# A change to a kernel

A Trainium2 kernel in raw Bass. Each change is traced through the code before it is run; then its result is given, and at the end why.

## The inputs

From the reference program:

~~~python
D_MODEL = 1024
BATCH = 1
SEQ = 128
DEPTH = 2
DEC_BATCH = 1
DEC_SEQ = 256
PAST_LEN = 128
GRID_W = 64
EPS = 1e-6
ROPE_BASE = 10000.0
N_EVEN = (DEPTH + 1) // 2
N_ODD = DEPTH // 2
DA_HEADS = 4
DA_DIM = 64
DA_WIDTH = DA_HEADS * 2 * DA_DIM
Q_BLOCK = 128
GLA_HEADS = 4
GLA_DK = 64
GLA_DV = 128
GLA_WIDTH = GLA_HEADS * GLA_DV
GLA_GATE_RANK = 16
GLA_TAU = 16.0
GLA_CHUNK = 64
MIX_WIDTH = DA_WIDTH + GLA_WIDTH
IN0_WIDTHS = (2 * DA_HEADS * DA_DIM, 2 * DA_HEADS * DA_DIM, DA_HEADS * 2 * DA_DIM,
              GLA_HEADS * GLA_DK, GLA_HEADS * GLA_DK, GLA_HEADS * GLA_DV, GLA_HEADS * GLA_DV,
              2 * GLA_GATE_RANK)
IN0_WIDTH = sum(IN0_WIDTHS)
S5_GROUP_CH = 16
S5_GROUPS = D_MODEL // S5_GROUP_CH
S5_P = 64
PEER_HEADS = 8
PEER_NKEYS = 128
PEER_N = PEER_NKEYS * PEER_NKEYS
PEER_QDIM = 256
PEER_TOPK = 16
PEER_TOKEN_BLOCK = 128
kernel_name = "hybrid_diffusion_prefix_step"
F32 = jnp.float32
~~~

The reference program's inputs, by name, type and shape:

~~~text
x_prompt: float32 [1, 128, 1024]
x_sample: float32 [1, 256, 1024]
cache_da_k: float32 [1, 1, 128, 8, 64]
cache_da_v: float32 [1, 1, 128, 4, 128]
state_gla: float32 [1, 1, 2, 4, 64, 128]
state_s5: float32 [1, 1, 2, 64, 64, 2]
c: float32 [1, 1024]
c_ctx: float32 [1024]
ada_w: float32 [2, 1024, 6144]
ada_b: float32 [2, 6144]
norm_g: float32 [2, 2, 1024]
final_norm_g: float32 [1024]
mix0_w_in: float32 [1, 1024, 3104]
mix0_w_out: float32 [1, 1024, 1024]
da_lam: float32 [1, 4, 64]
da_subln_g: float32 [1, 128]
gla_gate_up: float32 [1, 2, 16, 256]
gla_gate_bias: float32 [1, 2, 256]
gla_norm_g: float32 [1, 128]
s5_w_in: float32 [1, 1024, 1024]
s5_a_re: float32 [1, 2, 64, 64]
s5_a_im: float32 [1, 2, 64, 64]
s5_log_dt: float32 [1, 2, 64]
s5_b_re: float32 [1, 2, 64, 64, 16]
s5_b_im: float32 [1, 2, 64, 64, 16]
s5_c_re: float32 [1, 2, 64, 16, 64]
s5_c_im: float32 [1, 2, 64, 16, 64]
s5_d: float32 [1, 1024]
s5_w_out: float32 [1, 1024, 2048]
peer_w_query: float32 [2, 1024, 2048]
peer_sub_keys: float32 [2, 8, 2, 128, 128]
peer_u: float32 [2, 16384, 1024]
peer_v: float32 [2, 16384, 1024]
~~~

## The kernel

This version passes the check below. Parts that the changes do not touch are left out, as marked.

~~~python
import math
from contextlib import ExitStack
import numpy as np
import concourse.bass as bass
from concourse import mybir
from concourse.alu_op_type import AluOpType as ALU
ACT = mybir.ActivationFunctionType
F32 = mybir.dt.float32
F32R = mybir.dt.float32r
F16 = mybir.dt.float16
I32 = mybir.dt.int32
U32 = mybir.dt.uint32
X_AXIS = mybir.AxisListType.X
P = 128
D = 1024
KC = D // P
T = 384
TP = 128
# ... lines 19 to 21 left out
HEADS = 4
CHUNK = 64
# ... lines 24 to 26 left out
NKEYS = 128
NEG = -3.0e38
GATE_SCALE = 1024.0
MODS = 6 * KC
# ... lines 31 to 40 stand in the diff
    r = np.zeros((P, P), np.float32)
    for d in range(P):
        if d % 32 < 16:
# ... lines 44 to 46 left out
    c[:, C_ROT:C_ROT + P] = r.T
    c[:, C_IOTA:C_IOTA + P] = np.arange(P)
# ... lines 49 to 66 left out
        self.nc, self.sems, self.name, self.mem = nc, sems, name, ExitStack()
# ... lines 68 to 71 left out
    def sb(self, name, shape, dt=F32):
        return self.mem.enter_context(self.nc.sbuf_tensor(f"{self.name}_{name}", shape, dt))
    def ps(self, name, shape):
        return self.mem.enter_context(self.nc.psum_tensor(f"{self.name}_{name}", shape, F32))
    def sem(self, name):
        return self.sems.new(f"{self.name}_{name}")
# ... lines 78 to 88 left out
    def __init__(self, eng, sem, base=0):
        self.eng, self.sem, self.base, self.n = eng, sem, base, 0
    def done(self, ins):
        self.n += 1
        ins.then_inc(self.sem, 1)
        return ins
    def settle(self):
        self.eng.wait_ge(self.sem, self.base + self.n)
def r32(ap):
    return ap.bitcast(F32R)
def hi_part(nc, out, x):
    return nc.vector.tensor_copy(r32(out), x)
def lo_part(nc, out, x, hi):
    return nc.vector.tensor_tensor(r32(out), x, hi, ALU.subtract)
def modulation(nc, sems, cx, d):
    NW = 3
    N = 2 * 12
    with Stage(nc, sems, "mod") as s:
# ... lines 107 to 110 left out
        acc, tr = s.ps("acc", [P, NW, 512]), s.ps("tr", [P, NW, 512])
        small, loaded = s.sem("small"), [s.sem(f"w{i}_loaded") for i in range(NW)]
        sig, silu = s.sem("sigmoid"), s.sem("silu")
        summed, copied, turned, stored = s.sem("summed"), s.sem("copied"), s.sem("turned"), s.sem("stored")
        own, cleared = s.sem("dve"), s.sem("rows_cleared")
        with nc.Block() as block:
# ... lines 117 to 123 stand in the diff
                sp.dma_start(cx.finalg[:], d["final_g"]).then_inc(small, 16)
                with sp.Fori(0, N // NW) as i:
                    for u in range(NW):
                        sp.wait_ge(summed, i * NW + u + 1)
                        sp.dma_start(w[:, u], d["ada_w"][bass.ds(i * NW + u, 1)].rearrange("a p k n -> p (a k) n")).then_inc(loaded[u], 16)
            @block.tensor
            def _(pe):
                pe.sem_inc(summed, NW)
                pe.sem_inc(turned, NW)
                pe.wait_ge(silu, 1)
                with pe.Fori(0, N // NW) as i:
                    for u in range(NW):
                        pe.wait_ge(loaded[u], i * 16 + 16)
                        pe.wait_ge(copied, i * NW + u + 1)
                        for k in range(KC):
                            mm = pe.matmul(acc[0:2, u, :], sg[:, k, :], w[:, u, k, :], start=k == 0, stop=k == KC - 1)
# ... lines 140 to 147 left out
            def _(act):
# ... lines 149 to 152 left out
                with act.Fori(0, N // NW) as i:
                    for u in range(NW):
                        act.wait_ge(summed, i * NW + u + 1 + NW)
                        act.wait_ge(turned, i * NW + u + 1)
                        nc.scalar.activation(row[0:2, u], acc[0:2, u, :], ACT.Copy).then_inc(copied, 1)
            @block.vector
            def _(dve):
                dve.sem_inc(stored, NW)
                st = Steps(dve, own)
# ... lines 162 to 167 stand in the diff
                    for u in range(NW):
                        dve.wait_ge(turned, i * NW + u + 1 + NW)
                        nc.vector.tensor_copy(cx.modT[:, bass.ds((i * NW + u) * 4, 4), :],
                                              tr[:, u].rearrange("p (b c) -> p b c", b=4)[:, :, 0:2]).then_inc(stored, 1)
                dve.wait_ge(stored, N + NW)
                m = cx.modT[:]
                st.done(nc.vector.tensor_tensor(m, m, bias[:].rearrange("p l j -> p (l j)").unsqueeze(2).to_broadcast([P, 2 * MODS, 2]), ALU.add))
# ... lines 175 to 183 left out
def norm(nc, sems, cx, name, hi, lo, layer=0, which=0, m=None, gate=None, final=None):
# ... lines 185 to 187 left out
        ready, squared, summed, rooted, own, stored = (s.sem(x) for x in ("x_ready", "squared", "summed", "rooted", "dve", "stored"))
        with nc.Block() as block:
            @block.tensor
            def _(pe):
                for k in range(KC):
                    pe.wait_ge(squared, k + 1)
                    mm = pe.matmul(ss[:], cx.ones[:], sq[:, k], start=k == 0, stop=k == KC - 1)
                mm.then_inc(summed, 1)
            @block.scalar
            def _(act):
                for k in range(KC):
                    act.wait_ge(ready, k + 1)
                    nc.scalar.activation(sq[:, k], cx.x[:, k], ACT.Square).then_inc(squared, 1)
                act.wait_ge(summed, 1)
                nc.scalar.activation(root[:], ss[:], ACT.Sqrt, bias=cx.eps[:, 0:1], scale=1.0 / D).then_inc(rooted, 1)
# ... lines 203 to 235 left out
                def _(sp):
                    sp.wait_ge(stored, KC)
                    sp.dma_start(final, h[:]).then_inc(ready, 16)
                    sp.wait_ge(ready, KC + 16)
def linear(nc, sems, name, w_dram, n, hi, lo, out):
    NW = 3 if n % 3 == 0 else 4
    with Stage(nc, sems, name) as s:
        w, wh, wl = (s.sb(x, [P, NW, KC, P]) for x in ("w", "wh", "wl"))
        acc = s.ps("acc", [P, NW, 512])
        loaded = [s.sem(f"w{i}_loaded") for i in range(NW)]
        masked, split, summed, copied = (s.sem(x) for x in ("masked", "split", "summed", "copied"))
        with nc.Block() as block:
            @block.sync
            def _(sp):
                with sp.Fori(0, n // NW) as i:
                    for u in range(NW):
                        sp.wait_ge(split, i * NW + u + 1)
                        sp.dma_start(w[:, u], w_dram[bass.ds(i * NW + u, 1)].rearrange("a p k m -> p (a k) m")).then_inc(loaded[u], 16)
# ... lines 254 to 264 left out
            def _(pe):
                pe.sem_inc(summed, NW)
                with pe.Fori(0, n // NW) as i:
                    for u in range(NW):
                        pe.wait_ge(split, i * NW + u + 1 + NW)
                        pe.wait_ge(copied, i * NW + u + 1)
                        for k in range(KC):
# ... lines 272 to 274 left out
                            mm = pe.matmul(o, r32(wl[:, u, k]), r32(hi[:, k]), start=False, stop=k == KC - 1)
                        mm.then_inc(summed, 1)
            @block.scalar
            def _(act):
                act.sem_inc(copied, NW)
                with act.Fori(0, n // NW) as i:
                    for u in range(NW):
                        act.wait_ge(summed, i * NW + u + 1 + NW)
                        nc.scalar.activation(out[:, bass.ds(i * NW + u, 1)].rearrange("p a t -> p (a t)"), acc[:, u, 0:T], ACT.Copy).then_inc(copied, 1)
def values(nc, sems, cx, d, hi, lo, v):
    with Stage(nc, sems, "val") as s:
# ... lines 286 to 296 stand in the diff
                    dve.wait_ge(loaded[j], 16)
                    hi_part(nc, wh[:, j], w[:, j]).then_inc(masked, 1)
                    dve.wait_ge(masked, j + 1)
                    lo_part(nc, wl[:, j], w[:, j], wh[:, j]).then_inc(split, 1)
            @block.tensor
            def _(pe):
                for j in range(2):
                    pe.wait_ge(split, j + 1)
                    for t in range(NT):
                        o, cols = acc[:, 3 * j + t, :], slice(t * P, (t + 1) * P)
                        for k in range(KC):
                            pe.matmul(o, r32(hi[:, k, cols]), r32(wh[:, j, k]), start=k == 0, stop=False)
                            pe.matmul(o, r32(hi[:, k, cols]), r32(wl[:, j, k]), start=False, stop=False)
                            mm = pe.matmul(o, r32(lo[:, k, cols]), r32(wh[:, j, k]), start=False, stop=k == KC - 1)
                        mm.then_inc(summed, 1)
            @block.scalar
            def _(act):
                for j in range(2):
                    for t in range(NT):
                        act.wait_ge(summed, 3 * j + t + 1)
                        nc.scalar.activation(v[:, t, j, :], acc[:, 3 * j + t, :], ACT.Copy)
def rope(nc, sems, cx, y):
    LS = T - TP
    with Stage(nc, sems, "rope") as s:
        rot = s.ps("rot", [P, 4, 512])
        a, b = s.sb("a", [P, 4, LS]), s.sb("b", [P, 4, LS])
        turned, own = s.sem("turned"), s.sem("dve")
        with nc.Block() as block:
            @block.tensor
            def _(pe):
# ... lines 327 to 339 stand in the diff
    SC = 64 ** -0.5
    LAM0 = 0.8 - 0.6 * math.exp(-0.3 * 0)
    items = [(h, q) for h in range(HEADS) for q in range(NT)]
    nk = [P if q == 0 else T for _, q in items]
    with Stage(nc, sems, "att") as s:
# ... lines 345 to 347 left out
        mx, nm, den, rd, rl = (s.sb(n, [P, 2, 2]) for n in ("mx", "nm", "den", "rd", "rl"))
        e, a, tt, at = s.sb("e", [P, 2, 2, T]), s.sb("a", [P, 2, T]), s.sb("tt", [P, 2, T]), s.sb("at", [P, 2, T])
        kn = s.sb("kn", [P, HEADS, P])
        sc, tr, ob = s.ps("sc", [P, 2, 2, 512]), s.ps("tr", [P, 2, 512]), s.ps("ob", [P, 2, 512])
        loaded, out = s.sem("caches_loaded"), s.sem("k_v_stored")
        lexp, own = s.sem("lam_exp"), s.sem("dve")
        scored, maxed, expd, mixed, turned, tcopied, attended, ocopied = (
            s.sem(x) for x in ("scored", "maxed", "exp", "mixed", "turned", "turned_copied", "attended", "o_copied"))
# ... lines 356 to 358 left out
            def _(sp):
                sp.dma_start(lp[:], d["da_lam"]).then_inc(loaded, 16)
                sp.dma_start(ck[:], d["cache_k"]).then_inc(loaded, 16)
                sp.dma_start(cv[:], d["cache_v"]).then_inc(loaded, 16)
                sp.dma_start(d["new_v"], v[:, 0, 0, :]).then_inc(out, 16)
                sp.wait_ge(kcopied, 1)
                sp.dma_start(d["new_k"], kn[:]).then_inc(out, 16)
                sp.wait_ge(out, 32)
# ... lines 367 to 463 left out
def head_norm(nc, sems, cx, name, o, g_dram, factor, hi, lo, r=None):
# ... lines 465 to 468 left out
        loaded, squared, summed, rooted, gated, own = (s.sem(x) for x in ("g_loaded", "squared", "summed", "rooted", "gated", "dve"))
        with nc.Block() as block:
            @block.sync
            def _(sp):
                sp.dma_start(g[:], g_dram).then_inc(loaded, 16)
            @block.scalar
            def _(act):
                nc.scalar.activation(sq[:], o[:], ACT.Square).then_inc(squared, 1)
                if r is not None:
                    nc.scalar.activation(sg[:], r, ACT.Sigmoid).then_inc(gated, 1)
                for h in range(HEADS):
                    act.wait_ge(summed, h + 1)
                    nc.scalar.activation(root[:, h], ss[:, h, 0:T], ACT.Sqrt, bias=cx.eps[:, 0:1], scale=1.0 / P).then_inc(rooted, 1)
            @block.tensor
            def _(pe):
                pe.wait_ge(squared, 1)
                for h in range(HEADS):
                    pe.matmul(ss[:, h, 0:T], cx.ones[:], sq[:, h], start=True, stop=True).then_inc(summed, 1)
# ... lines 487 to 505 left out
def gla(nc, sems, cx, d, y, v, o):
    QG, KG, LOW = 8, 10, 16
    X = 4
    with Stage(nc, sems, "gla") as s:
# ... lines 510 to 514 left out
        S = s.sb("S", [P, X, NCH, P])
# ... lines 516 to 519 left out
        loaded, gated, biased, own = s.sem("loaded"), s.sem("gates"), s.sem("biased"), s.sem("dve")
        logs, cums, ends, decays = s.sem("act"), s.sem("cumsum"), s.sem("ends"), s.sem("decays")
        keyed, turned, tcopied, updated, folded = (s.sem(x) for x in ("k_end", "k_turned", "k_copied", "kv", "state"))
        scored, masked, outed, ocopied, stored = (s.sem(x) for x in ("scored", "masked", "o_done", "o_copied", "stored"))
# ... lines 524 to 527 left out
        with nc.Block() as block:
            @block.sync
            def _(sp):
                sp.dma_start(gu[:], d["gate_up"]).then_inc(loaded, 16)
                sp.dma_start(gb[:], d["gate_bias"]).then_inc(loaded, 16)
                sp.dma_start(s0[:], d["state_gla"]).then_inc(loaded, 16)
                sp.wait_ge(folded, len(steps))
                sp.dma_start(d["new_gla"], sf[:]).then_inc(stored, 16)
                sp.wait_ge(stored, 16)
# ... lines 537 to 583 left out
            def _(dve):
# ... lines 585 to 597 left out
                st.done(nc.vector.tensor_tensor(z[:], m[:], az[:], ALU.subtract))
                st.settle()
                st.done(nc.vector.tensor_scalar(z[:], z[:], 1.0 / 16.0, None, ALU.mult))
# ... lines 601 to 609 stand in the diff
                st.done(nc.vector.tensor_copy(bl[:, 0:2], bc[:, 0:2, :, CHUNK - 1]))
                ins = nc.vector.tensor_copy(bl[:, 2:4], bc[:, 2:4, :, 0])
                st.done(ins)
                st.settle()
                dve.sem_inc(cums, 1)
                for x in range(X):
                    ins = nc.vector.tensor_tensor(z[:, x].rearrange("p (c i) -> p c i", c=NCH),
                                                  bl[:, x].unsqueeze(2).to_broadcast([P, NCH, CHUNK]),
                                                  bc[:, x], ALU.subtract)
# ... lines 619 to 630 left out
                for i, (x, chunks, q, j) in enumerate(steps):
# ... lines 632 to 636 left out
                    for hh in range(2):
                        r = slice(64 * hh, 64 * hh + 64)
                        dst = (sf, unread)[q][r, x, :] if last else S[r, x, chunks[q][j + 1], :]
                        ins = nc.vector.scalar_tensor_tensor(dst, S[r, x, c, :], el[r, x, c:c + 1], wk[r, i % 4, hh * P:(hh + 1) * P],
                                                             ALU.mult, ALU.add)
                    ins.then_inc(folded, 1)
                for i in range(len(items)):
                    if i >= 2:
# ... lines 645 to 651 stand in the diff
                act.wait_ge(biased, X)
                nc.scalar.activation(az[:], z[:], ACT.Abs).then_inc(logs, 1)
                act.wait_ge(logs, 1)
                nc.scalar.activation(az[:], az[:], ACT.Exp, scale=-1.0).then_inc(logs, 1)
# ... lines 656 to 659 left out
                nc.scalar.activation(az[:], b[:], ACT.Exp, scale=-1.0).then_inc(decays, 1)
# ... lines 661 to 663 left out
                for x in range(X):
                    act.wait_ge(turned, x + 1)
                    nc.scalar.activation(ken[:, x].rearrange("p t k -> p (t k)"), wk[:, x, 0:T], ACT.Copy).then_inc(tcopied, 1)
# ... lines 667 to 673 stand in the diff
        sc, sc2 = s.sb("sc", [P, 2, J, NKEYS]), s.sb("sc2", [P, J, NKEYS])
        v16, ix, ixf, dx = s.sb("v16", [P, J, TOPK]), s.sb("ix", [P, J, TOPK], U32), s.sb("ixf", [P, J, TOPK]), s.sb("dx", [P, J, TOPK])
        cand, cand2 = s.sb("cand", [P, PH, NCAND]), s.sb("cand2", [P, PH, NCAND])
        top, pos = s.sb("top", [P, PH, TOPK]), s.sb("pos", [P, PH, TOPK], U32)
# ... lines 678 to 683 stand in the diff
        read = s.sem("scores_read")
        with nc.Block() as block:
            @block.sync
            def _(sp):
                sp.dma_start(keys[:], keys_dram).then_inc(loaded, 16)
            @block.tensor
            def _(pe):
                pe.wait_ge(loaded, 16)
                for t in range(NT):
                    for j in range(J):
                        if t and j % 4 == 0:
                            pe.wait_ge(copied, 4 * (t - 1) + j // 4 + 1)
                        mm = pe.matmul(ps[:, j // 4, (j % 4) * P:(j % 4 + 1) * P], q[:, j, t * P:(t + 1) * P], keys[:, j, :], start=True, stop=True)
                        if j % 4 == 3:
                            mm.then_inc(scored, 1)
# ... lines 699 to 705 stand in the diff
            @block.scalar
            def _(act):
                def exps(t):
                    act.wait_ge(sub, t + 1)
                    nc.scalar.activation(ex[:], ex[:], ACT.Exp).then_inc(expd, 1)
                for t in range(NT):
                    if t >= 2:
                        exps(t - 2)
                        act.wait_ge(read, t - 1)
                    for b in range(4):
                        act.wait_ge(scored, 4 * t + b + 1)
                        nc.scalar.activation(sc[:, t % 2, 4 * b:4 * b + 4].rearrange("p j n -> p (j n)"), ps[:, b, :], ACT.Copy).then_inc(copied, 1)
# ... lines 718 to 720 left out
            def _(dve):
                st = Steps(dve, own)
# ... lines 723 to 730 stand in the diff
                    for j in range(J):
                        ins = vec.max(v16[:, j, 0:8], x[:, j])
                    st.done(ins)
                    st.settle()
                    for j in range(J):
# ... lines 736 to 742 stand in the diff
                        ins = vec.max(v16[:, j, 8:16], sc2[:, j])
                    st.done(ins)
                    st.settle()
                    for j in range(J):
                        ins = vec.max_index(ix[:, j, 8:16], v16[:, j, 8:16], sc2[:, j])
# ... lines 748 to 801 left out
                    st.done(vec.tensor_tensor(posf[:], posf[:], row[:], ALU.subtract))
                    st.settle()
                    st.done(vec.tensor_tensor(ge[:], posf[:].unsqueeze(2).to_broadcast([P, P, TOPK]), sixteen, ALU.is_ge))
                    st.settle()
                    st.done(vec.tensor_tensor(pv, gv, dxr[:, :, 1].unsqueeze(2).to_broadcast([P, PH, TOPK, TOPK]), ALU.mult))
                    st.settle()
                    st.done(vec.tensor_reduce(pick[:, t % 2, 1], pr[:], X_AXIS, ALU.add))
                    dve.wait_ge(expd, t + 1)
                    st.done(vec.tensor_reduce(den[:], ex[:], X_AXIS, ALU.add))
# ... lines 811 to 816 stand in the diff
                    dve.sem_inc(picked, 1)
# ... lines 818 to 936 stand in the diff
                        for lhs, rhs in ((wh, vh), (wh, vl), (wl, vh)):
                            for c in range(2):
                                mm = pe.matmul(acc[:, 2 * t + c, :], r32(lhs[:, b, w]), r32(rhs[:, b, c * 512:(c + 1) * 512]),
                                               start=False, stop=False, skip_group_check=True)
# ... lines 941 to 955 stand in the diff
        tr = s.ps("tr", [P, 2, 512])
        copied, turned, added = s.sem("copied"), s.sem("turned"), s.sem("added")
        with nc.Block() as block:
            @block.scalar
            def _(act):
                for n in range(2 * NT):
                    nc.scalar.activation(out[:, n // 2, (n % 2) * 512:(n % 2 + 1) * 512], acc[:, n, :], ACT.Copy).then_inc(copied, 1)
            @block.tensor
            def _(pe):
                for n in range(2 * NT):
                    pe.wait_ge(copied, n + 1)
                    if n >= 2:
                        pe.wait_ge(added, n - 1)
                    for j in range(4):
                        mm = pe.transpose(tr[:, n % 2, j * P:(j + 1) * P], out[:, n // 2, (4 * (n % 2) + j) * P:(4 * (n % 2) + j + 1) * P], cx.ident)
                    mm.then_inc(turned, 1)
# ... lines 972 to 981 left out
NPAIR = 32
NPD = 2 * NPAIR
QUAD = 4
# ... lines 985 to 990 left out
        lr, li, den, t1, t2 = (s.sb(n, [P, NPD]) for n in ("lr", "li", "den", "t1", "t2"))
        loaded, own, act_done, asked = s.sem("loaded"), s.sem("dve"), s.sem("act"), s.sem("asked")
# ... lines 993 to 995 left out
            def _(sp):
                sp.dma_start(raw[:], d["s5_par"]).then_inc(loaded, 16)
                sp.dma_start(par.h0[:], d["state_s5"]).then_inc(loaded, 16)
                sp.dma_start(par.dskip[:], d["s5_d"]).then_inc(loaded, 16)
            @block.scalar
            def _(act):
                act.wait_ge(loaded, 48)
                nc.scalar.activation(dt[:], raw[:, 2], ACT.Exp).then_inc(act_done, 1)
                act.wait_ge(asked, 1)
                nc.scalar.activation(par.mag[:], t1[:], ACT.Exp).then_inc(act_done, 1)
                act.wait_ge(asked, 2)
                nc.scalar.activation(s2[:], r[:], ACT.Sin, scale=0.5).then_inc(act_done, 1)
                nc.scalar.activation(sn[:], r[:], ACT.Sin).then_inc(act_done, 1)
# ... lines 1009 to 1067 left out
        bu, yp, tr = s.ps("bu", [P, 2, 2, 512]), s.ps("yp", [P, 512]), s.ps("tr", [P, 2, 512])
        b_loaded, c_loaded, own, pool_own = s.sem("b_loaded"), s.sem("c_loaded"), s.sem("dve"), s.sem("pool")
        bbar, turned, btc, quad_ready = s.sem("bbar"), s.sem("b_turned"), s.sem("b_copied"), s.sem("quad_ready")
        table, laid, driven, pre, zdone, xr, xi, projected, ydone, zeroed, taken = (
            s.sem(n) for n in ("tables", "laid", "driven", "premultiplied", "z", "x_re", "x_im", "projected", "y_done", "zeroed", "finals"))
# ... lines 1073 to 1079 left out
            def _(sp):
                sp.sem_inc(projected, NI)
                with sp.Fori(0, NQ) as q:
                    sp.wait_ge(ydone, q + 1)
                    sp.dma_start(bw[:], d["s5_b"][bass.ds(q, 1)].rearrange("a p r d m -> p (a r) d m")).then_inc(b_loaded, 16)
                    sp.wait_ge(projected, q * NI + NI)
                    sp.dma_start(cw[:], d["s5_c"][bass.ds(q, 1)].rearrange("a p r d j m -> p (a r) d j m")).then_inc(c_loaded, 16)
# ... lines 1087 to 1245 left out
        gelud, own = s.sem("gelu"), s.sem("dve")
        with nc.Block() as block:
            @block.scalar
            def _(act):
                for k in range(KC):
                    nc.scalar.activation(g[:, k], y[:, k], ACT.Gelu_apprx_tanh).then_inc(gelud, 1)
            @block.vector
            def _(dve):
                for k in range(KC):
                    dve.wait_ge(gelud, k + 1)
                    ins = hi_part(nc, hi[:, k], g[:, k])
                ins.then_inc(own, 1)
                dve.wait_ge(own, 1)
                lo_part(nc, lo[:], g[:], hi[:])
# ... lines 1260 to 1265 left out
            def _(act):
                for k in range(KC):
                    nc.scalar.activation(sg[:, k], zz[:, KC + k], ACT.Sigmoid).then_inc(sig, 1)
            @block.vector
            def _(dve):
                for k in range(KC):
                    dve.wait_ge(sig, k + 1)
                    nc.vector.tensor_tensor(m[:, k], sg[:, k], zz[:, k], ALU.mult)
class Context:
    def mod(self, layer, j):
        return self.modT[:, layer * MODS + j * KC:layer * MODS + (j + 1) * KC, :]
# ... lines 1277 to 1312 stand in the diff
            with Stage(nc, sems, "o0") as s2:
                o = s2.sb("o", [P, HEADS, T])
                rope(nc, sems, cx, y)
                attention(nc, sems, cx, d, y, v, o)
                head_norm(nc, sems, cx, "dan", o, d["subln_g"], 1.0 - (0.8 - 0.6 * math.exp(-0.3 * 0)), hi[:, 0:HEADS], lo[:, 0:HEADS])
                gla(nc, sems, cx, d, y, v, o)
                head_norm(nc, sems, cx, "gln", o, d["gla_g"], 1.0, hi[:, HEADS:KC], lo[:, HEADS:KC], r=y[:, 12:16])
            m = y[:, 0:KC]
            linear(nc, sems, "out0", d["w_out0"], KC, hi, lo, m)
# ... lines 1322 to 1325 left out
        with Stage(nc, sems, "l1") as s:
            hi, lo, zz = s.sb("hi", [P, KC, T]), s.sb("lo", [P, KC, T]), s.sb("zz", [P, 2 * KC, T])
# ... lines 1328 to 1333 left out
                par.rot, par.coef, par.h0 = s2.sb("rot", [P, 2, NPD]), s2.sb("coef", [P, 2, NPD]), s2.sb("h0", [P, 2, NPD])
                fin = s2.sb("fin", [P, 2, NPD])
                stored = s2.sem("stored")
# ... lines 1337 to 1340 left out
                    def _(sp):
                        sp.dma_start(d["new_s5"], fin[:]).then_inc(stored, 16)
                        sp.wait_ge(stored, 16)
# ... lines 1344 to 1354 left out
        def _(dve):
            for k in range(KC):
                for c, a, b in SEGS:
                    x = cx.x[:, k, a:b]
                    nc.vector.scalar_tensor_tensor(x, m[:, k, a:b], cx.mod(layer, 2)[:, k, c:c + 1], x, ALU.mult, ALU.add)
# ... lines 1360 to 1399 left out
        both = np.zeros((2, 2, 64, 2, NPAIR, 2, 16), np.float32)
# ... lines 1401 to 1431 left out
~~~

## The check

Each version is built for the chip and then run in the instruction-level simulator with its race detector on. The run must end, and the outputs must be finite and agree with the reference within bounds. A version can fail by a data race, a semaphore race, a deadlock, NaN or inf, wrong values, a read of memory that it has not written, or a refusal by the build. The simulator fills memory that was never written with NaN and refuses most reads of bytes that still belong to an earlier tile. The race detector takes semaphore waits and drains, with what follows from them, as order. Queue order serves between TensorE's matmuls and transposes, except in the row-tile case below; on another engine it does not order a compute instruction's write after an earlier compute instruction's read, whatever the distance. It also counts as data races, when nothing orders them, two engines on one PSUM bank and 32-partition quadrant, reads included; two matmuls from different row tiles of one tiling mode into one bank and quadrant; and two Pool instructions in which different Q7 cores both read or both write the same 16 partitions, the cores being counted from each operand's start partition. A wait on an engine's compute instruction covers its earlier compute instructions. Most reads of SBUF or PSUM bytes last written under another tensor's name are refused, padding included.

## Change 1, to the kernel above

~~~diff
--- before.py
+++ after.py
@@ -31,10 +31,10 @@
 CAND_LEN = [TOPK // (a + 1) for a in range(TOPK)]
 CAND_START = [sum(CAND_LEN[:a]) for a in range(TOPK)]
 NCAND = sum(CAND_LEN)
-C_ID, C_ROT, C_IOTA, C_MF, C_MB, C_CH = 0, 128, 256, 384, 512, 640
-C_ST, C_LEN, C_I16 = 1024, 1040, 1056
-C_COS, C_SIN = 1072, 1072 + 256
-C_ALL = C_SIN + 256
+C_ID, C_ST, C_LEN, C_I16, C_IOTA = 0, 128, 144, 160, 176
+C_KEEP = 304
+C_ROT, C_MF, C_MB, C_CH, C_COS, C_SIN = 304, 432, 560, 688, 1072, 1328
+C_ALL = 1584
 def constants():
     c = np.zeros((P, C_ALL), np.float32)
     c[:, C_ID:C_ID + P] = np.eye(P)
@@ -117,7 +117,7 @@
             @block.sync
             def _(sp):
                 sp.dma_start(cond[:], d["cond"]).then_inc(small, 16)
-                sp.dma_start(cx.const[:], d["consts"]).then_inc(small, 16)
+                sp.dma_start(cx.const[:], d["consts"][:, 0:C_KEEP]).then_inc(small, 16)
                 sp.dma_start(bias[:], d["ada_b"]).then_inc(small, 16)
                 sp.dma_start(normg[:], d["norm_g"]).then_inc(small, 16)
                 sp.dma_start(cx.x[:], d["x"]).then_inc(small, 16)
@@ -162,6 +162,8 @@
                 nc.vector.memset(row[:], 0.0).then_inc(cleared, 1)
                 st.done(nc.vector.memset(cx.ones[:], 1.0))
                 st.done(nc.vector.memset(cx.eps[:], EPS))
+                dve.wait_ge(small, 96)
+                st.done(nc.vector.tensor_copy(cx.iota[:], cx.const[:, C_IOTA:C_IOTA + P]))
                 dve.wait_ge(sig, 1)
                 nc.vector.tensor_tensor(sg[:], sg[:], cond[:], ALU.mult).then_inc(silu, 1)
                 with dve.Fori(0, N // NW) as i:
@@ -286,11 +288,14 @@
         w, wh, wl = (s.sb(x, [P, 2, KC, 512]) for x in ("w", "wh", "wl"))
         acc = s.ps("acc", [P, 6, 512])
         loaded, split, masked, summed = [s.sem("w0_loaded"), s.sem("w1_loaded")], s.sem("split"), s.sem("masked"), s.sem("summed")
+        tables = s.sem("tables_loaded")
         with nc.Block() as block:
             @block.sync
             def _(sp):
                 for j in range(2):
                     sp.dma_start(w[:, j], d["w_v"][j]).then_inc(loaded[j], 16)
+                sp.dma_start(cx.const0[:], d["consts"][:, C_KEEP:C_ALL]).then_inc(tables, 16)
+                sp.wait_ge(tables, 16)
             @block.vector
             def _(dve):
                 for j in range(2):
@@ -327,13 +332,13 @@
                 for j in range(8):
                     if j >= 4:
                         pe.wait_ge(own, 3 * (j - 3))
-                    pe.matmul(rot[:, j % 4, 0:LS], cx.const[:, C_ROT:C_ROT + P], y[:, j, TP:T], start=True, stop=True).then_inc(turned, 1)
+                    pe.matmul(rot[:, j % 4, 0:LS], cx.const0[:, C_ROT - C_KEEP:C_ROT - C_KEEP + P], y[:, j, TP:T], start=True, stop=True).then_inc(turned, 1)
             @block.vector
             def _(dve):
                 for j in range(8):
                     dve.wait_ge(turned, j + 1)
-                    nc.vector.tensor_tensor(a[:, j % 4], y[:, j, TP:T], cx.const[:, C_COS:C_COS + LS], ALU.mult).then_inc(own, 1)
-                    nc.vector.tensor_tensor(b[:, j % 4], rot[:, j % 4, 0:LS], cx.const[:, C_SIN:C_SIN + LS], ALU.mult).then_inc(own, 1)
+                    nc.vector.tensor_tensor(a[:, j % 4], y[:, j, TP:T], cx.const0[:, C_COS - C_KEEP:C_COS - C_KEEP + LS], ALU.mult).then_inc(own, 1)
+                    nc.vector.tensor_tensor(b[:, j % 4], rot[:, j % 4, 0:LS], cx.const0[:, C_SIN - C_KEEP:C_SIN - C_KEEP + LS], ALU.mult).then_inc(own, 1)
                     dve.wait_ge(own, 3 * j + 2)
                     nc.vector.tensor_tensor(y[:, j, TP:T], a[:, j % 4], b[:, j % 4], ALU.add).then_inc(own, 1)
 def attention(nc, sems, cx, d, y, v, o):
@@ -601,9 +606,9 @@
                 st.settle()
                 for x in range(X):
                     if x < 2:
-                        out, g, keep = b[:, x], z[:, x], cx.const[:, C_CH:C_CH + T]
+                        out, g, keep = b[:, x], z[:, x], cx.const0[:, C_CH - C_KEEP:C_CH - C_KEEP + T]
                     else:
-                        out, g, keep = b[:, x][:, ::-1], z[:, x][:, ::-1], cx.const[:, C_CH:C_CH + T]
+                        out, g, keep = b[:, x][:, ::-1], z[:, x][:, ::-1], cx.const0[:, C_CH - C_KEEP:C_CH - C_KEEP + T]
                     st.done(nc.vector.tensor_tensor_scan(out, keep, g, 0.0, ALU.mult, ALU.add))
                 st.settle()
                 bc = b[:].rearrange("p x (c i) -> p x c i", c=NCH)
@@ -645,7 +650,7 @@
                         dve.wait_ge(outed, i - 1)
                     for dr in range(2):
                         dve.wait_ge(scored, 2 * i + dr + 1)
-                        mask = cx.const[:, (C_MF, C_MB)[dr]:(C_MF, C_MB)[dr] + P].bitcast(I32)
+                        mask = cx.const0[:, (C_MF, C_MB)[dr] - C_KEEP:(C_MF, C_MB)[dr] - C_KEEP + P].bitcast(I32)
                         nc.vector.copy_predicated(am[:, i % 2, dr, :], mask, wk[:, 2 * (i % 2) + dr, 0:P]).then_inc(masked, 1)
             @block.scalar
             def _(act):
@@ -667,7 +672,7 @@
                 for h in range(HEADS):
                     act.wait_ge(outed, NT * (h + 1))
                     nc.scalar.activation(o[:, h, :], ob[:, h % 2, 0:T], ACT.Copy).then_inc(ocopied, 1)
-def retrieve(nc, sems, cx, name, keys_dram, q, i1T, i2T, gT):
+def retrieve(nc, sems, cx, name, keys_dram, q, i1T, i2T, gh, gl):
     J = 2 * PH
     with Stage(nc, sems, name) as s:
         keys = s.sb("keys", [P, J, NKEYS])
@@ -678,6 +683,7 @@
         posf, ex, den, row = s.sb("posf", [P, P]), s.sb("ex", [P, PH, TOPK]), s.sb("den", [P, PH, 1]), s.sb("row", [P, P])
         ge, pr = s.sb("ge", [P, P, TOPK]), s.sb("pr", [P, P, TOPK])
         pick = s.sb("pick", [P, 2, 3, P])
+        g16 = s.sb("g16", [P, P], F16)
         ps, tr = s.ps("ps", [P, 4, 512]), s.ps("tr", [P, 2, 512])
         loaded, scored, copied, own = s.sem("keys_loaded"), s.sem("scored"), s.sem("copied"), s.sem("dve")
         sub, expd, picked, turned, stored = (s.sem(x) for x in ("cand_sub", "exp", "picked", "turned", "stored"))
@@ -699,7 +705,7 @@
                 for t in range(NT):
                     pe.wait_ge(picked, t + 1)
                     if t >= 2:
-                        pe.wait_ge(stored, 3 * (t - 1))
+                        pe.wait_ge(stored, t - 1)
                     for a in range(3):
                         mm = pe.transpose(tr[:, t % 2, a * P:(a + 1) * P], pick[:, t % 2, a, :], cx.ident)
                     mm.then_inc(turned, 1)
@@ -723,8 +729,14 @@
                 vec = nc.vector
                 def take(a):
                     dve.wait_ge(turned, a + 1)
-                    for dst, k in ((i1T, 0), (i2T, 1), (gT, 2)):
-                        vec.tensor_copy(dst[:, a * P:(a + 1) * P], tr[:, a % 2, k * P:(k + 1) * P]).then_inc(stored, 1)
+                    cols = slice(a * P, (a + 1) * P)
+                    for dst, k in ((i1T, 0), (i2T, 1)):
+                        vec.tensor_copy(dst[:, cols], tr[:, a % 2, k * P:(k + 1) * P])
+                    st.done(vec.tensor_copy(g16[:], tr[:, a % 2, 2 * P:3 * P]))
+                    st.settle()
+                    st.done(vec.tensor_copy(gh[:, cols], g16[:]))
+                    st.settle()
+                    vec.tensor_tensor(gl[:, cols], tr[:, a % 2, 2 * P:3 * P], gh[:, cols], ALU.subtract).then_inc(stored, 1)
                 for t in range(NT):
                     dve.wait_ge(copied, 4 * t + 4)
                     x = sc[:, t % 2]
@@ -736,7 +748,6 @@
                         vec.max_index(ix[:, j, 0:8], v16[:, j, 0:8], x[:, j])
                         ins = vec.match_replace(sc2[:, j], v16[:, j, 0:8], x[:, j], NEG)
                     st.done(ins)
-                    ins.then_inc(read, 1) if False else None
                     st.settle()
                     dve.sem_inc(read, 1)
                     for j in range(J):
@@ -811,6 +822,8 @@
                     st.settle()
                     st.done(vec.reciprocal(den[:], den[:]))
                     st.settle()
+                    st.done(vec.tensor_scalar(den[:], den[:], GATE_SCALE, None, ALU.mult))
+                    st.settle()
                     st.done(vec.tensor_tensor(pick[:, t % 2, 2].rearrange("p (h k) -> p h k", h=PH), ex[:],
                                               den[:].to_broadcast([P, PH, TOPK]), ALU.mult))
                     st.settle()
@@ -818,119 +831,141 @@
                     if t:
                         take(t - 1)
                 take(NT - 1)
-IB = 64
-def gates(nc, sems, cx, name, half, i1T, i2T, gT, G):
-    TB = 8
+IB = 32
+TB = T // IB
+RT = 4
+ROUNDS = TB // RT
+def experts(nc, sems, cx, name, d, layer, hi, lo, picks, A, acc, value=None, gate=None, score=None):
+    i1T, i2T, gh, gl = picks
     with Stage(nc, sems, name) as s:
-        gs, gh, gl = s.sb("gs", [P, T]), s.sb("gh", [P, T]), s.sb("gl", [P, T])
-        ghf = s.sb("ghf", [P, T], F16)
-        NB = 4
-        o1, oh, ol = s.sb("o1", [P, NB, P], F16), s.sb("oh", [P, NB, IB], F16), s.sb("ol", [P, NB, IB], F16)
-        ps = s.ps("ps", [P, 2, TB, IB])
-        own, hot, mul, copied = s.sem("dve"), s.sem("one_hots"), s.sem("multiplied"), s.sem("copied")
-        N = T // TB
-        with nc.Block() as block:
-            @block.vector
-            def _(dve):
-                st = Steps(dve, own)
-                st.done(nc.vector.tensor_scalar(gs[:], gT[:], GATE_SCALE, None, ALU.mult))
-                st.settle()
-                st.done(nc.vector.tensor_copy(ghf[:], gs[:]))
-                st.settle()
-                st.done(nc.vector.tensor_copy(gh[:], ghf[:]))
-                st.settle()
-                st.done(nc.vector.tensor_tensor(gl[:], gs[:], gh[:], ALU.subtract))
-                st.settle()
-                io1 = cx.const[:, C_IOTA:C_IOTA + P]
-                io2 = cx.const[:, C_IOTA + IB * half:C_IOTA + IB * half + IB]
-                with dve.Fori(0, N) as i:
-                    for u in range(TB):
-                        b, t = u % NB, bass.ds(i * TB + u, 1)
-                        dve.wait_ge(mul, i * TB + u + 1)
-                        nc.vector.tensor_scalar(o1[:, b], io1, i1T[:, t], None, ALU.is_equal)
-                        nc.vector.tensor_scalar(oh[:, b], io2, i2T[:, t], gh[:, t], ALU.is_equal, ALU.mult)
-                        nc.vector.tensor_scalar(ol[:, b], io2, i2T[:, t], gl[:, t], ALU.is_equal, ALU.mult).then_inc(hot, 1)
-            @block.tensor
-            def _(pe):
-                pe.sem_inc(mul, NB)
-                with pe.Fori(0, N // 2) as i:
-                    for b in range(2):
-                        pe.wait_ge(copied, i * 2 + b + 1)
-                        for u in range(TB):
-                            pe.wait_ge(hot, i * 2 * TB + b * TB + u + 1)
-                            pe.matmul(ps[:, b, u, :], o1[:, u % NB], oh[:, u % NB], start=True, stop=False)
-                            pe.matmul(ps[:, b, u, :], o1[:, u % NB], ol[:, u % NB], start=False, stop=True).then_inc(mul, 1)
-            @block.scalar
-            def _(act):
-                act.sem_inc(copied, 2)
-                with act.Fori(0, N // 2) as i:
-                    for b in range(2):
-                        act.wait_ge(mul, i * 2 * TB + (b + 1) * TB + NB)
-                        nc.scalar.activation(G[:, :, bass.ds(i * 2 * TB + b * TB, TB)], ps[:, b].rearrange("p t i -> p i t"),
-                                             ACT.Copy, scale=1.0 / GATE_SCALE).then_inc(copied, 1)
-def experts(nc, sems, cx, name, half, u_dram, v_dram, hi, lo, G, acc):
-    with Stage(nc, sems, name) as s:
-        ur, uh, ul = (s.sb(x, [P, 2, KC, P]) for x in ("ur", "uh", "ul"))
-        vr, vh, vl = (s.sb(x, [P, 2, D]) for x in ("vr", "vh", "vl"))
-        ge, wh, wl = s.sb("ge", [P, 2, T]), s.sb("wh", [P, 2, T]), s.sb("wl", [P, 2, T])
-        sp_ = s.ps("s", [P, 2, 512])
+        if score is not None:
+            ur, uh, ul = (s.sb(x, [P, 2, KC, P]) for x in ("ur", "uh", "ul"))
+        if value is not None:
+            vr, vh, vl = (s.sb(x, [P, 2, D]) for x in ("vr", "vh", "vl"))
+            wh, wl = s.sb("wh", [P, 2, T]), s.sb("wl", [P, 2, T])
+        if gate is not None:
+            o1 = s.sb("o1", [P, 2, TB, P], F16)
+            eq, oh, ol = (s.sb(x, [P, 2, TB, IB], F16) for x in ("eq", "oh", "ol"))
+        bank = s.ps("s", [P, 2, 512])
         uload, vload = [s.sem("u0_loaded"), s.sem("u1_loaded")], [s.sem("v0_loaded"), s.sem("v1_loaded")]
-        own, usplit, vsplit, wsplit = s.sem("dve"), s.sem("u_split"), s.sem("v_split"), s.sem("w_split")
-        scored, gelud, valued = s.sem("scored"), s.sem("gelu"), s.sem("valued")
-        PER = 4
+        uhigh, vhigh, usplit, vsplit, whigh, wsplit = (s.sem(x) for x in ("u_high", "v_high", "u_split", "v_split", "w_high", "w_split"))
+        scored, gelud, valued, compared, hot, gated, applied = (
+            s.sem(x) for x in ("scored", "gelu", "valued", "compared", "one_hots", "gated", "gates_applied"))
         with nc.Block() as block:
             @block.sync
             def _(sp):
                 with sp.Fori(0, IB // 2) as i:
                     for b in range(2):
-                        n = i * 2 + b
-                        sp.wait_ge(usplit, n + 1)
-                        sp.dma_start(ur[:, b], u_dram[bass.ds(i * 2 + (b + half * IB), 1)].rearrange("a p (k m) -> p (a k) m", k=KC)).then_inc(uload[b], 16)
-                        sp.wait_ge(vsplit, n + 1)
-                        sp.dma_start(vr[:, b], v_dram[bass.ds(i * 2 + (b + half * IB), 1)].rearrange("a p m -> p (a m)")).then_inc(vload[b], 16)
+                        if score is not None:
+                            sp.wait_ge(usplit, i * 2 + b + 1)
+                            src = d["peer_u"][layer, bass.ds(i * 2 + (b + score * IB), 1)]
+                            sp.dma_start(ur[:, b], src.rearrange("a p (k m) -> p (a k) m", k=KC)).then_inc(uload[b], 16)
+                        if value is not None:
+                            sp.wait_ge(vsplit, i * 2 + b + 1)
+                            src = d["peer_v"][layer, bass.ds(i * 2 + (b + value * IB), 1)]
+                            sp.dma_start(vr[:, b], src.rearrange("a p m -> p (a m)")).then_inc(vload[b], 16)
+            @block.scalar
+            def _(act):
+                def round_tables(n, b, turn):
+                    if score is not None:
+                        act.wait_ge(uload[b], turn * 16 + 16)
+                        act.wait_ge(scored, n + 1)
+                        nc.scalar.activation(r32(uh[:, b]), ur[:, b], ACT.Copy).then_inc(uhigh, 1)
+                    if value is not None:
+                        act.wait_ge(vload[b], turn * 16 + 16)
+                        act.wait_ge(valued, n + 1)
+                        nc.scalar.activation(r32(vh[:, b]), vr[:, b], ACT.Copy).then_inc(vhigh, 1)
+                def gelu(n, b):
+                    if score is None:
+                        return
+                    act.wait_ge(scored, n + 1 + 2)
+                    if value is not None:
+                        act.wait_ge(wsplit, n + 1)
+                    out = A[:, score % 2, bass.ds(n, 1), :].rearrange("p a t -> p (a t)")
+                    nc.scalar.activation(out, bank[:, b, 0:T], ACT.Gelu_apprx_tanh).then_inc(gelud, 1)
+                act.sem_inc(gelud, 2)
+                round_tables(0, 0, 0)
+                with act.Fori(0, IB // 2 - 1) as i:
+                    round_tables(i * 2 + 1, 1, i)
+                    gelu(i * 2, 0)
+                    round_tables(i * 2 + 2, 0, i + 1)
+                    gelu(i * 2 + 1, 1)
+                round_tables(IB - 1, 1, IB // 2 - 1)
+                gelu(IB - 2, 0)
+                gelu(IB - 1, 1)
             @block.vector
             def _(dve):
+                v = nc.vector
+                def prepare(n, b):
+                    if score is not None:
+                        dve.wait_ge(uhigh, n + 1)
+                        lo_part(nc, ul[:, b], ur[:, b], uh[:, b]).then_inc(usplit, 1)
+                    if value is not None:
+                        dve.wait_ge(vhigh, n + 1)
+                        lo_part(nc, vl[:, b], vr[:, b], vh[:, b]).then_inc(vsplit, 1)
+                        w = A[:, value % 2, bass.ds(n, 1), :].rearrange("p a t -> p (a t)")
+                        hi_part(nc, wh[:, b], w).then_inc(whigh, 1)
+                        dve.wait_ge(whigh, n + 1)
+                        lo_part(nc, wl[:, b], w, wh[:, b]).then_inc(wsplit, 1)
+                    if gate is not None:
+                        toks = bass.ds(n * TB, TB)
+                        dve.wait_ge(gated, n * ROUNDS + ROUNDS)
+                        small = [P, TB, IB]
+                        v.tensor_tensor(eq[:, b], cx.iota[:, gate * IB:gate * IB + IB].unsqueeze(1).to_broadcast(small),
+                                        i2T[:, toks].unsqueeze(2).to_broadcast(small), ALU.is_equal).then_inc(compared, 1)
+                        v.tensor_tensor(o1[:, b], cx.iota[:].unsqueeze(1).to_broadcast([P, TB, P]),
+                                        i1T[:, toks].unsqueeze(2).to_broadcast([P, TB, P]), ALU.is_equal)
+                        dve.wait_ge(compared, n + 1)
+                        v.tensor_tensor(oh[:, b], eq[:, b], gh[:, toks].unsqueeze(2).to_broadcast(small), ALU.mult)
+                        v.tensor_tensor(ol[:, b], eq[:, b], gl[:, toks].unsqueeze(2).to_broadcast(small), ALU.mult).then_inc(hot, 1)
+                def apply(n, b):
+                    if gate is None:
+                        return
+                    for r in range(ROUNDS):
+                        g = (b * ROUNDS + r) % 2
+                        dve.wait_ge(gated, n * ROUNDS + r + 1 + 2 * ROUNDS)
+                        at = A[:, gate % 2, :, bass.ds(n * TB + r * RT, RT)]
+                        v.scalar_tensor_tensor(at, bank[:, g, T:512].rearrange("p (t i) -> p i t", t=RT), 1.0 / GATE_SCALE,
+                                               at, ALU.mult, ALU.mult).then_inc(applied, 1)
                 dve.sem_inc(usplit, 2)
                 dve.sem_inc(vsplit, 2)
-                with dve.Fori(0, IB // 2) as i:
-                    for b in range(2):
-                        n, base = i * 2 + b, (i * 2 + b) * PER
-                        dve.wait_ge(uload[b], i * 16 + 16)
-                        dve.wait_ge(scored, n + 1)
-                        hi_part(nc, uh[:, b], ur[:, b]).then_inc(own, 1)
-                        dve.wait_ge(own, base + 1)
-                        lo_part(nc, ul[:, b], ur[:, b], uh[:, b]).then_inc(usplit, 1)
-                        dve.wait_ge(vload[b], i * 16 + 16)
-                        dve.wait_ge(valued, n + 1)
-                        hi_part(nc, vh[:, b], vr[:, b]).then_inc(own, 1)
-                        dve.wait_ge(own, base + 2)
-                        lo_part(nc, vl[:, b], vr[:, b], vh[:, b]).then_inc(vsplit, 1)
-                        dve.wait_ge(gelud, n + 1)
-                        nc.vector.tensor_tensor(ge[:, b], ge[:, b], G[:, bass.ds(n, 1), :].rearrange("p a t -> p (a t)"), ALU.mult).then_inc(own, 1)
-                        dve.wait_ge(own, base + 3)
-                        hi_part(nc, wh[:, b], ge[:, b]).then_inc(own, 1)
-                        dve.wait_ge(own, base + 4)
-                        lo_part(nc, wl[:, b], ge[:, b], wh[:, b]).then_inc(wsplit, 1)
-            @block.scalar
-            def _(act):
-                with act.Fori(0, IB // 2) as i:
-                    for b in range(2):
-                        n = i * 2 + b
-                        act.wait_ge(scored, n + 1 + 2)
-                        act.wait_ge(valued, n + 1)
-                        nc.scalar.activation(ge[:, b], sp_[:, b, 0:T], ACT.Gelu_apprx_tanh).then_inc(gelud, 1)
+                dve.sem_inc(applied, 2)
+                prepare(0, 0)
+                with dve.Fori(0, IB // 2 - 1) as i:
+                    prepare(i * 2 + 1, 1)
+                    apply(i * 2, 0)
+                    prepare(i * 2 + 2, 0)
+                    apply(i * 2 + 1, 1)
+                prepare(IB - 1, 1)
+                apply(IB - 2, 0)
+                apply(IB - 1, 1)
             @block.tensor
             def _(pe):
+                def gates(n, b, r):
+                    if gate is None:
+                        return
+                    g = (b * ROUNDS + r) % 2
+                    pe.wait_ge(hot, n + 1)
+                    pe.wait_ge(applied, n * ROUNDS + r + 1)
+                    for t in range(RT):
+                        o = bank[:, g, T + t * IB:T + (t + 1) * IB]
+                        pe.matmul(o, o1[:, b, r * RT + t], oh[:, b, r * RT + t], start=True, stop=False)
+                        mm = pe.matmul(o, o1[:, b, r * RT + t], ol[:, b, r * RT + t], start=False, stop=True)
+                    mm.then_inc(gated, 1)
                 def scores(n, b):
+                    if score is None:
+                        return
                     pe.wait_ge(usplit, n + 1 + 2)
+                    pe.wait_ge(gelud, n + 1)
+                    o = bank[:, b, 0:T]
                     for k in range(KC):
-                        o = sp_[:, b, 0:T]
                         pe.matmul(o, r32(uh[:, b, k]), r32(hi[:, k]), start=k == 0, stop=False)
                         pe.matmul(o, r32(uh[:, b, k]), r32(lo[:, k]), start=False, stop=False)
                         mm = pe.matmul(o, r32(ul[:, b, k]), r32(hi[:, k]), start=False, stop=k == KC - 1)
                     mm.then_inc(scored, 1)
                 def contract(n, b):
-                    pe.wait_ge(vsplit, n + 1 + 2)
+                    if value is None:
+                        return
                     pe.wait_ge(wsplit, n + 1)
                     for t in range(NT):
                         w = slice(t * P, (t + 1) * P)
@@ -941,15 +976,15 @@
                     mm.then_inc(valued, 1)
                 pe.sem_inc(scored, 2)
                 pe.sem_inc(valued, 2)
-                scores(0, 0)
-                with pe.Fori(0, IB // 2 - 1) as i:
-                    scores(i * 2 + 1, 1)
-                    contract(i * 2, 0)
-                    scores(i * 2 + 2, 0)
-                    contract(i * 2 + 1, 1)
-                scores(IB - 1, 1)
-                contract(IB - 2, 0)
-                contract(IB - 1, 1)
+                pe.sem_inc(gated, 2 * ROUNDS)
+                with pe.Fori(0, IB // 2) as i:
+                    for b in range(2):
+                        n = i * 2 + b
+                        gates(n, b, 0)
+                        contract(n, b)
+                        gates(n, b, 1)
+                        scores(n, b)
+                        gates(n, b, 2)
 def add_experts(nc, sems, cx, name, layer, acc):
     with Stage(nc, sems, name) as s:
         out = s.sb("out", [P, NT, D])
@@ -1277,36 +1312,40 @@
 class S5Parameters:
     pass
 def peer(nc, sems, cx, d, layer):
+    groups = NKEYS // IB
     with Stage(nc, sems, f"peer{layer}") as s:
         hi, lo = s.sb("hi", [P, KC, T]), s.sb("lo", [P, KC, T])
-        i1T, i2T, gT = s.sb("i1T", [P, T]), s.sb("i2T", [P, T]), s.sb("gT", [P, T])
+        picks = s.sb("i1T", [P, T], F16), s.sb("i2T", [P, T], F16), s.sb("gh", [P, T]), s.sb("gl", [P, T])
         norm(nc, sems, cx, f"n{layer}1", hi, lo, layer, 1)
         with Stage(nc, sems, f"pq{layer}") as s2:
             q = s2.sb("q", [P, 2 * PH, T])
             linear(nc, sems, f"ql{layer}", d["w_query"][layer], 2 * PH, hi, lo, q)
-            retrieve(nc, sems, cx, f"ret{layer}", d["sub_keys"][layer], q, i1T, i2T, gT)
+            retrieve(nc, sems, cx, f"ret{layer}", d["sub_keys"][layer], q, *picks)
         acc = s.ps("acc", [P, 2 * NT, 512])
         with Stage(nc, sems, f"pe{layer}") as s3:
-            G = s3.sb("G", [P, IB, T])
+            A = s3.sb("A", [P, 2, IB, T])
             with nc.Block() as block:
                 @block.vector
                 def _(dve):
                     nc.vector.memset(acc[:], 0.0)
-            for half in range(NKEYS // IB):
-                gates(nc, sems, cx, f"gt{layer}{half}", half, i1T, i2T, gT, G)
-                experts(nc, sems, cx, f"ex{layer}{half}", half, d["peer_u"][layer], d["peer_v"][layer], hi, lo, G, acc)
+            for step in range(groups + 2):
+                of = lambda g: g if 0 <= g < groups else None
+                experts(nc, sems, cx, f"ex{layer}{step}", d, layer, hi, lo, picks, A, acc,
+                        score=of(step), gate=of(step - 1), value=of(step - 2))
         add_experts(nc, sems, cx, f"ad{layer}", layer, acc)
 def build(nc, d):
     sems = Semaphores(nc)
     with Stage(nc, sems, "g") as g:
         cx = Context()
-        cx.const, cx.x = g.sb("const", [P, C_ALL]), g.sb("x", [P, KC, T])
+        cx.const, cx.x = g.sb("const", [P, C_KEEP]), g.sb("x", [P, KC, T])
         cx.modT, cx.scale = g.sb("modT", [P, 2 * MODS, 2]), g.sb("scale", [P, 2, 2, KC, 2])
         cx.ones, cx.eps, cx.finalg = g.sb("ones", [P, P]), g.sb("eps", [P, 1]), g.sb("finalg", [P, KC])
+        cx.iota = g.sb("iota", [P, P], F16)
         cx.ident = cx.const[:, C_ID:C_ID + P]
         modulation(nc, sems, cx, d)
         with Stage(nc, sems, "l0") as s:
             hi, lo, y, v = s.sb("hi", [P, KC, T]), s.sb("lo", [P, KC, T]), s.sb("y", [P, 18, T]), s.sb("v", [P, NT, 2, 512])
+            cx.const0 = s.sb("const0", [P, C_ALL - C_KEEP])
             norm(nc, sems, cx, "n00", hi, lo, 0, 0)
             linear(nc, sems, "in0", d["w_in0"], 18, hi, lo, y)
             values(nc, sems, cx, d, hi, lo, v)
~~~

### Trace

1. Hunks in order.
 - Constants: offsets are reordered into a kept part (columns 0 to 303) and a layer-0 part (304 to 1583).
 - `modulation`: loads only `C_KEEP` columns; writes `cx.iota` (F16).
 - `values`: loads `cx.const0` on the new semaphore `tables`.
 - `rope`, `gla`: read `cx.const0` at offsets less `C_KEEP`.
 - `retrieve`: returns `gh`/`gl` in place of `gT`; adds `g16`; `stored` drops from three increments per tile to one; `den` is scaled by `GATE_SCALE`.
 - `gates` is folded into `experts`: `IB` 32, two PSUM banks named `bank`, new semaphores, `A` in place of `G`.
 - `peer`: six steps pipeline score, gate and value groups. `build`: smaller `const`, new `iota` and `const0`.

2. Constants. ROT 304 to 431, MF 432 to 559, MB 560 to 687, CH 688 to 1071, COS 1072 to 1327, SIN 1328 to 1583, and `C_ALL` is 1584. `const0` has 1280 columns, and SIN less 304 ends at 1280. The slices are in bounds.

3. Does `iota` read `const` before it lands? The `small` DMAs are cond, const, bias, norm_g, x and final_g: six times 16 is 96, which `dve.wait_ge(small, 96)` demands in full. Integers up to 127 are exact in F16. Closed.

4. Who writes `const0` before `rope`? `sp.dma_start(cx.const0[:], ...)` in `values`, with `sp.wait_ge(tables, 16)` inside the block. `rope` and `gla` are called later within "l0", whose stage holds the buffer. Closed.

5. `take`: two index copies carry no semaphore, but the last `tensor_tensor` carries `stored`, and a wait on it covers earlier DVE instructions. PE at t=2 waits `stored >= 1`, that is take(0), before reusing `tr` slot 0. The write of `g16` is settled before it is read, and `gh` is settled before the subtraction, which has one PSUM input only. A second take rewrites `g16` after the earlier `settle`. The gates are scaled by 1024 before the split and divided by it in `apply`. Closed.

6. Space in the fullest expert step, bytes per partition. `A` 2*32*384*4 = 98304; u tables 24576; v tables 24576; `wh`/`wl` 6144; `o1` 6144; `eq`/`oh`/`ol` 4608; `hi`/`lo` 24576; picks 4608: 193536. Globals: const 1216, x 12288, modT 768, scale 256, ones 512, eps padded 32, finalg 32, iota 256: 15360. Total 208896. The Trainium skill's SBUF page gives about 208 KiB usable, so about 3,900 remain. PSUM is 6 + 2 = 8 banks. It fits on the printed lines.

7. Deadlock in a full step? n=0: ACT rounds the tables, DVE prepares 0, PE does gates(0,0), contract(0), gates(0,1), scores(0). gates(0,2) needs `applied >= 3`, one real apply. DVE reaches apply(0) after prepare(1), which needs `uhigh` 2 and `vhigh` 2; ACT gives those with `scored >= 2` and `valued >= 2`, met by the seeds of 2. prepare(1) needs `gated >= 6`, the seed. apply(0) round 0 needs `gated >= 7`, met by gates(0,0). For n=2, `prepare` needs `gated` 9, three real rounds, all of n=0. For n=31, `prepare` needs 96, that is 90 real, rounds through n=29. No cycle.

8. `A` reuse: score and value share parity. `gelu(n)` waits `wsplit >= n+1`, after the DVE reads block n. The gate group uses the other half. Closed.

9. Banks now. `TB` = 12, `ROUNDS` = 3, g = (3b + r) % 2. For b=0 the rounds hit banks 0, 1, 0; for b=1 they hit 1, 0, 1. Scores(n,b) use columns 0 to 383 of bank b, gates columns 384 to 511 of bank g. So rounds 0 and 2 share the bank of the same trip's scores. All outputs span 128 partitions, so every quadrant is shared.

10. Accumulation bits: can a gate `start=True` spoil the scores? All 24 score matmuls are issued without gates between them, and each gate pair closes before the next. Clearing bits leaves data intact, as the Trainium skill's PSUM page states. Values are unharmed in queue order.

11. Is PE's scores write of bank b ordered against DVE's read of round 0 in the same bank? Step 1 (score=1, gate=0), n=0: gates(0,0,0) writes bank 0 and raises `gated` to 7. DVE may then run apply round 0, reading `bank[:, 0, T:512]`. PE goes on: gates(0,0,1) waits `applied >= 2`, the seed; scores(0,0) waits `usplit >= 3` and `gelud >= 1`, the latter the seed. Neither covers apply(0) round 0, which raises `applied` to 3. In the other direction, that apply waits only `gated >= 7`, issued before the scores. The preceding prepare(1) waits on `uhigh` 2, for which ACT needs `scored >= 2`, the seed. Nothing orders the two.

12. Does a middle trip close it? n=2: scores(2,0) follows gates(2,0,1), which waits `applied >= 8`, six real, rounds of trips 0 and 1 only. Round 0 of trip 2 is the seventh. scores also wait `gelud >= 3`, one real gelu, trip 0. apply(2) round 0 waits `gated >= 13`, seven real, before scores(2). Still open. Last trip, n=31: gates(31,1,1) waits `applied >= 95`, 93 real, rounds up to trip 30; round 0 of trip 31 is the 94th. Open too.

13. A second place: after scores(0,0) raises `scored` to 3, ACT's `gelu(0, 0)` reads bank 0 columns 0 to 383. PE's gates(0,0,2) writes bank 0 and waits `hot >= 1` and `applied >= 3` only, no `gelud`. ACT waits only `scored >= 3`. Unordered likewise, and DVE's apply reads of bank 0 have no order with that ACT read either.

14. Do disjoint columns save these? The Trainium skill's PSUM page says two engines on one bank and quadrant collide whatever the columns, reads included, and are to be guarded by bank. The check counts the same.

15. Weighing: step 0 has no gate, so scores and gelu there are guarded by `gelud` and `scored`. From step 1 the banks are shared by TensorE, VectorE and ScalarE with column-wise guards only, on every trip. Data-level order is sound, and no hang or refusal was found earlier. The forecast is a PSUM bank conflict in the first step that has both score and gate.

Verdict before the run: it fails with a data race (chance of passing: 4 in 100).

### Result

The version failed with a data race.

~~~text
PsumBankConflict: PSUM bank conflict (core 0): DVE READ(ex01_s) and the earlier PE WRITE(ex01_s) both use PSUM bank 6, partitions 0-31, and nothing orders them: the earlier instruction is PE instruction #2595 and engine DVE is only synchronized with PE instructions through #2565.
Prior Instruction I-3805 :  PE Matmult out=[dt.float32@ex01_s_set:[[1024, 128], [1, 384]]] in=[dt.float32r@peer0_hi_set+2688:[[3072, 128], [1, 384]], dt.float32r@ex01_uh_set+896:[[2048, 128], [1, 128]]] start_tensor_calc=False stop_tensor_calc=False tile_size=(128, 128) tile_position=(0, 0) 
Current Instruction I-3643 : DVE TensorScalarPtr out=[dt.float32@pe0_A_set:R[DVE_tmp_3641][[24576, 128], [384, 32], [1, 4]]] in=[dt.float32@ex01_s_set+384:[[1024, 128], [1, 32], [32, 4]], 0.0009765625, dt.float32@pe0_A_set:R[DVE_tmp_3641][[24576, 128], [384, 32], [1, 4]]] op0=AluOpType.mult reverse0=False op1=AluOpType.mult reverse1=False apply_transpose=False is_tensor_scalar_addr=False is_scalar_tensor_tensor=True is_tensor_tensor_scan=False negate_second_output=False  update:S[ex01_gates_applied]++1
~~~

## Trying a fix

Step 11 found this: in `ex01`, DVE's `apply` read of `ex01_s` offset 384 and PE's 384-column score matmul share PSUM bank 6, which is `bank` slot 0. Scores and gates each need a bank of their own, with single-slot seeds; this also closes step 13.

~~~diff
--- before.py
+++ after.py
@@ -883,6 +883,6 @@
                         act.wait_ge(wsplit, n + 1)
                     out = A[:, score % 2, bass.ds(n, 1), :].rearrange("p a t -> p (a t)")
-                    nc.scalar.activation(out, bank[:, b, 0:T], ACT.Gelu_apprx_tanh).then_inc(gelud, 1)
-                act.sem_inc(gelud, 2)
+                    nc.scalar.activation(out, bank[:, 0, 0:T], ACT.Gelu_apprx_tanh).then_inc(gelud, 1)
+                act.sem_inc(gelud, 1)
                 round_tables(0, 0, 0)
                 with act.Fori(0, IB // 2 - 1) as i:
@@ -923,12 +923,11 @@
                         return
                     for r in range(ROUNDS):
-                        g = (b * ROUNDS + r) % 2
                         dve.wait_ge(gated, n * ROUNDS + r + 1 + 2 * ROUNDS)
                         at = A[:, gate % 2, :, bass.ds(n * TB + r * RT, RT)]
-                        v.scalar_tensor_tensor(at, bank[:, g, T:512].rearrange("p (t i) -> p i t", t=RT), 1.0 / GATE_SCALE,
+                        v.scalar_tensor_tensor(at, bank[:, 1, T:512].rearrange("p (t i) -> p i t", t=RT), 1.0 / GATE_SCALE,
                                                at, ALU.mult, ALU.mult).then_inc(applied, 1)
                 dve.sem_inc(usplit, 2)
                 dve.sem_inc(vsplit, 2)
-                dve.sem_inc(applied, 2)
+                dve.sem_inc(applied, 1)
                 prepare(0, 0)
                 with dve.Fori(0, IB // 2 - 1) as i:
@@ -945,9 +944,8 @@
                     if gate is None:
                         return
-                    g = (b * ROUNDS + r) % 2
                     pe.wait_ge(hot, n + 1)
                     pe.wait_ge(applied, n * ROUNDS + r + 1)
                     for t in range(RT):
-                        o = bank[:, g, T + t * IB:T + (t + 1) * IB]
+                        o = bank[:, 1, T + t * IB:T + (t + 1) * IB]
                         pe.matmul(o, o1[:, b, r * RT + t], oh[:, b, r * RT + t], start=True, stop=False)
                         mm = pe.matmul(o, o1[:, b, r * RT + t], ol[:, b, r * RT + t], start=False, stop=True)
@@ -958,5 +956,5 @@
                     pe.wait_ge(usplit, n + 1 + 2)
                     pe.wait_ge(gelud, n + 1)
-                    o = bank[:, b, 0:T]
+                    o = bank[:, 0, 0:T]
                     for k in range(KC):
                         pe.matmul(o, r32(uh[:, b, k]), r32(hi[:, k]), start=k == 0, stop=False)
~~~

Slot 0 is now written by scores and read by `gelu`; slot 1 is written by gates and read by `apply`. Seeds of 1 make each PE write wait for the previous read. The new risk is a deadlock: `gates(n, b, 1)` now needs `apply` round 0, which follows `prepare(n+1)`. That needs only scores and contract of n-1, so no cycle appears. Space is unchanged. A fault in later stages, hidden so far, is the main remaining risk. Chance of passing: 82 in 100.

The patched version passed the check.

The run confirms that the build accepts the patch and that the check finds no race or deadlock; the patched version was not run on a chip. It cures the fault, since scores and gates no longer share a bank. The try's "each need a bank of their own" is too strict: the rule also allows a shared bank where waits order every access by one engine against the other engines' accesses to it. It gives up alternation of two slots for both, even in step 0, which has no gates, and step 4, which has no scores. The forecast's "needs only scores and contract of n-1" is false: `prepare(n+1)` also awaits the gate rounds of n-1, through `gated`.

## Why change 1 failed

The rule, in the check and on the Trainium skill's PSUM page, is order by bank and quadrant, whatever the columns. Before the change `gates` and `experts` ran in separate blocks. `copied` ordered PE's next gate write to a bank behind ACT's read, and `scores` of a slot followed `contract` of two blocks back, whose `wsplit` wait came after that slot's gelu.

On a chip, the PSUM page says such overlap raises `PSUM_COLLISION` and colliding reads mostly return wrong data; not run here.

The trace in hindsight. The forecast was right, and step 11 decided it. Step 12 showed that the pair stays open on later trips.

One clause of step 15 is too wide: `groups` is 4, so only steps 1 to 3 have both `score` and `gate`; step 4 has no score and step 5 has neither. The forecast does not rest on it. Recounted: step 6's total, 193536 + 15360 = 208896, holds, as do step 7's `gated` seed of 6 and step 12's seventh and 94th rounds.

Step 13's second pair, gelu's read against `gates(0,0,2)` and the DVE reads, follows from the code but was not reported. The patched version lacks it, since gates and scores use different banks.

To carry over. When a change packs a second producer and reader into the unused columns of a PSUM bank, list every pair of accesses by different engines to that bank and quadrant, reads included, and find the waits that order each, since semaphores kept per column range need not order them.
